# A change to a kernel

A Trainium2 kernel in Tile for eight cores. Each change is traced through the code before it is run; then its result is given, and at the end why.

## The inputs

From the reference program:

~~~python
D_MODEL = 2048
BATCH = 1
SEQ = 256
DEPTH = 1
CHUNK = 64
EPS = 1e-6
NEG_INF = -1e30
GMLP_BLOCK = 128
GMLP_GROUPS = 8
GMLP_WIDTH = 1024
GMLP_GROUP_DIM = GMLP_WIDTH // GMLP_GROUPS
ATT_HEADS = 16
ATT_HEAD_DIM = 64
ATT_WIDTH = ATT_HEADS * ATT_HEAD_DIM
LEFT_CHUNKS = 8
BAND = LEFT_CHUNKS + 1
MAX_REL = 256
N_BRANCH = 2
IN_COLS = 2 * GMLP_WIDTH + 3 * ATT_WIDTH + N_BRANCH * D_MODEL
N_GROUPS = 4
EXPERTS_PER_GROUP = 8
TOP_K = 2
D_EXPERT = 512
N_MOD = 6
kernel_name = 'hybrid_gmlp_bandattn_hmoe_adaln'
_drawn_inputs = setup_float32
def setup_float32(seed: int = 0) -> dict:
    key = jax.random.key(0)
    ks = jax.random.split(key, 24)
    f32 = jnp.float32
    L, D = DEPTH, D_MODEL
    def nrm(k, shape, scale):
        return jax.random.normal(k, shape, f32) * scale
    return {
        'x': nrm(ks[0], (BATCH, SEQ, D), 1.0),
        'c': nrm(ks[1], (BATCH, D), 1.0),
        'ada_w': nrm(ks[2], (L, D, N_MOD * D), 0.5 * D ** -0.5),
        'ada_b': nrm(ks[3], (L, N_MOD * D), 0.02),
        'norm1_g': 1.0 + nrm(ks[4], (L, D), 0.1),
        'w_in': nrm(ks[5], (L, D, IN_COLS), D ** -0.5),
        'gmlp_ln_g': 1.0 + nrm(ks[6], (L, GMLP_WIDTH), 0.1),
        'gmlp_ln_b': nrm(ks[7], (L, GMLP_WIDTH), 0.02),
        'gmlp_w_s': nrm(ks[8], (L, GMLP_GROUPS, GMLP_BLOCK, GMLP_BLOCK), GMLP_BLOCK ** -0.5),
        'gmlp_b_s': 1.0 + nrm(ks[9], (L, GMLP_GROUPS, GMLP_BLOCK), 0.1),
        'rel_bias': nrm(ks[10], (L, ATT_HEADS, 2 * MAX_REL + 1), 0.5),
        'w_branch_a': nrm(ks[11], (L, GMLP_WIDTH, D), GMLP_WIDTH ** -0.5),
        'w_branch_b': nrm(ks[12], (L, ATT_WIDTH, D), ATT_WIDTH ** -0.5),
        'w_out': nrm(ks[13], (L, D, D), D ** -0.5),
        'norm2_g': 1.0 + nrm(ks[14], (L, D), 0.1),
        'w_group': nrm(ks[15], (L, D, N_GROUPS), D ** -0.5),
        'w_expert': nrm(ks[16], (L, N_GROUPS, D, EXPERTS_PER_GROUP), D ** -0.5),
        'w1': nrm(ks[17], (L, N_GROUPS, EXPERTS_PER_GROUP, D, D_EXPERT), D ** -0.5),
        'w3': nrm(ks[18], (L, N_GROUPS, EXPERTS_PER_GROUP, D, D_EXPERT), D ** -0.5),
        'w2': nrm(ks[19], (L, N_GROUPS, EXPERTS_PER_GROUP, D_EXPERT, D), D_EXPERT ** -0.5),
        'final_g': 1.0 + nrm(ks[20], (D,), 0.1),
    }
def setup_float32(seed=0):
    import zlib
    import numpy as np
    out = dict(_drawn_inputs(seed))
    spreads = {}
    factors = {'ada_b': 2.756,
     'gmlp_ln_g': 4.019,
     'gmlp_ln_b': 30.306,
     'gmlp_b_s': 4.245,
     'rel_bias': 3.328}
    for name, (base, spread) in spreads.items():
        noise = np.random.default_rng([zlib.crc32(name.encode()), seed]).standard_normal(out[name].shape)
        drawn = base * np.exp(spread * noise) if base else spread * noise
        out[name] = jnp.asarray(drawn.astype(out[name].dtype))
    for name, factor in factors.items():
        out[name] = (out[name] * factor).astype(out[name].dtype)
    return out
def setup_inputs():
    return {k: jnp.asarray(v).astype(jnp.bfloat16) for k, v in setup_float32(0).items()}
~~~

## The kernel

This version passes the check below. Parts that the changes do not touch are left out, as marked.

~~~python
import contextlib
import concourse.bass as bass
from concourse import mybir
from concourse.masks import make_identity
from concourse.replica_groups import CoreAddress, get_dma_mask_from_physical, logical_to_physical_core_id
G = [list(range(8))]
F32 = mybir.dt.float32
BF = mybir.dt.bfloat16
ALU = mybir.AluOpType
AF = mybir.ActivationFunctionType
AX = mybir.AxisListType
EPS = 1e-6
DEPTH = 3
BUFS = 24
CAP = 128
WIN = 80
NEG = -1e30
def input_shard_spec():
    ax = ("core_a", "core_b", "hbm")
    pair = ("core_a", "core_b")
    return {
        "x": (None, "hbm", None),
        "norm2_g": (None, ax),
        "gmlp_ln_g": (None, pair),
        "gmlp_ln_b": (None, pair),
# ... lines 26 to 38 left out
class Stream:
    def __init__(self, tc, pool, bufs):
        self.tc, self.nc, self.pool, self.bufs = tc, tc.nc, pool, bufs
        self.srcs, self.tiles, self.used, self.gone, self.dmas = [], [], 0, set(), []
    def load(self, dst, src, depth=DEPTH):
        d = self.nc.sync.dma_start(out=dst, in_=src)
        if len(self.dmas) >= depth:
            self.tc.add_manual_dep(d.ins, self.dmas[-depth].ins.name, mybir.DependencyInfo(mybir.DependencyClass.Sync, mybir.DependencyReason.DATA), reason="queue depth")
        self.dmas.append(d)
    def add(self, shape, src, cut=1):
        self.srcs.append((shape, src, cut))
        return len(self.srcs) - 1
    def pump(self):
        while len(self.tiles) < len(self.srcs) and len(self.tiles) < self.used + self.bufs:
            shape, src, cut = self.srcs[len(self.tiles)]
            t = self.pool.tile(shape, BF, name=f"w{len(self.tiles)}", tag="w")
            n = shape[1] // cut
            for i in range(cut):
                if len(shape) == 4 and i:
                    for k in (0, 2):
                        self.load(t[:, i, k:k + 2], src[:, i, k:k + 2], DEPTH + 2)
                elif len(shape) == 4:
                    self.load(t[:, i], src[:, i], DEPTH + 1)
                else:
                    sl = slice(i * n, (i + 1) * n)
                    self.load(t[:, sl], src[:, sl])
            self.tiles.append(t)
    def get(self, i):
        assert i < len(self.tiles), (i, len(self.tiles))
        return self.tiles[i]
    def done(self, i):
        self.gone.add(i)
        while self.used in self.gone:
            self.used += 1
        self.pump()
def kernel(tc, ins, outs):
    nc = tc.nc
    out = outs[0]
    pid = nc.sync.partition_id()
    pv = nc.vector.partition_id()
    V, A, P_, GP = nc.vector, nc.scalar, nc.tensor, nc.gpsimd
    ET = mybir.EngineType
    with contextlib.ExitStack() as st:
        wpool = st.enter_context(tc.tile_pool(name="w", bufs=BUFS))
        sb = st.enter_context(tc.tile_pool(name="sb", bufs=1))
        ps = st.enter_context(tc.tile_pool(name="ps", bufs=8, space=bass.MemoryType.PSUM))
        st.enter_context(tc.manual_schedule(engines={ET.SP, ET.PE, ET.DVE, ET.Activation}))
        def T(shape, dt=F32, name=None, bufs=1, tag=None):
            return sb.tile(shape, dt, name=name, tag=tag or name, bufs=bufs)
        def PS(shape, dt=F32, name="p"):
            return ps.tile(shape, dt, name=name, tag="ps")
        def xchg(dst, src, name, rearrange=None):
            with tc.collective(replica_groups=G, shared_outs=[dst], sems=1, stream=name) as cc:
                (recv,) = cc.sems
                kw = {"rearrange": "R p S f -> S p R f"} if rearrange else {"repeat": "R p f -> S p R f"}
                cc.remote_dma_broadcast_einops(dst, src, remote_sem=recv, **kw)
                cc.wait_inc(recv, 16, acquire=[dst])
        PIECES = [range(i, i + 2) for i in (2, 0, 4, 6)]
        def spread(dst, src, name):
            with tc.collective(replica_groups=G, shared_outs=[dst[:]], sems=4, stream=name) as cc:
                sems = cc.sems
                for arm in tc.SwitchCoreId([ET.Pool], n=128):
                    me = arm.logical % 8
                    phys = [logical_to_physical_core_id(arm.logical - me + i, arm.node_id_4) for i in range(8)]
                    for recv, slots in zip(sems, PIECES):
                        taken, moves = 0, []
                        for i in slots:
                            r = (me // 2 ^ (3, 2, 1, 0)[i // 2]) * 2 + i % 2
                            reach = get_dma_mask_from_physical(phys[me], phys[r]) & ~taken
                            n = 4 if slots[0] < 4 else 8
                            free = [e for e in range(16) if reach >> e & 1][:n]
                            assert len(free) == n
                            mask = sum(1 << e for e in free)
                            taken |= mask
                            a = CoreAddress.from_physical(phys[r])
                            moves.append(bass.RemoteDMATransfer(dma_engine_mask=mask, srcs=[src[:, i]],
                                                                dsts=[bass.Dst(dst[:, r ^ me], rid=a.rid, pnc=a.pnc, write_sem=recv.sem)]))
                        cc.remote_dma_fused(moves)
                for recv, q, n in zip(sems, (4, 6, 2, 0), (8, 8, 16, 16)):
                    cc.wait_inc(recv, n, acquire=[dst[:, q:q + 2]])
        def swap(dst, src, name):
            with tc.collective(replica_groups=G, shared_outs=[dst], sems=1, stream=name) as cc:
                (recv,) = cc.sems
                for arm in tc.SwitchCoreId([ET.Pool], n=128):
                    me = arm.logical % 8
                    here, there = (logical_to_physical_core_id(arm.logical - me + i, arm.node_id_4) for i in (me, me ^ 1))
                    a = CoreAddress.from_physical(there)
                    mask = get_dma_mask_from_physical(here, there)
                    assert mask == 0xffff
                    cc.remote_dma_fused([bass.RemoteDMATransfer(dma_engine_mask=mask, srcs=[src], dsts=[bass.Dst(dst, rid=a.rid, pnc=a.pnc, write_sem=recv.sem)])])
                cc.wait_inc(recv, 16, acquire=[dst])
        def blocks(p):
            b = p // 2
            b1 = p // 4 * 2 + (b + 1) % 2
            return [(b1 + 2) % 4, (b + 2) % 4, b1, b]
        ws = Stream(tc, wpool, BUFS)
        x, ada, win = ins["x"], ins["ada_w"], ins["w_in"]
        xt = T([128, 2, 2048], BF, "xt", tag="b8", bufs=3)
        ws.load(xt[:, 0, :], x[0])
        def adat(part):
            c = bass.ds(pid * 256 + part * 2048, 256)
            return [ws.add([128, 8, 256], ada[0, h * 1024:(h + 1) * 1024, c].rearrange("(k p) f -> p k f", p=128)) for h in range(2)]
        odd = pid % 2
        def wcol(base, step):
            c = bass.ds((pid // 2) * 256 + base + odd * step, 256)
            return [ws.add([128, 8, 256], win[0, h * 1024:(h + 1) * 1024, c].rearrange("(k p) f -> p k f", p=128)) for h in range(2)]
        adaA = [adat(i) for i in range(2)]
        wv, wq, wk = wcol(1024, 3072), wcol(0, 2048), wcol(3072, 0)
        wgt = [ws.add([128, 8, 256], win[0, h * 1024:(h + 1) * 1024, bass.ds(pid * 256 + b, 256)].rearrange("(k p) f -> p k f", p=128))
               for b in (5120, 7168) for h in range(2)]
        wa = ws.add([128, 8, 256], ins["w_branch_a"][0].rearrange("(k p) f -> p k f", p=128))
        wb = ws.add([128, 8, 256], ins["w_branch_b"][0].rearrange("(k p) f -> p k f", p=128))
        wo = [ws.add([128, 8, 256], ins["w_out"][0, h * 1024:(h + 1) * 1024, :].rearrange("(k p) f -> p k f", p=128)) for h in range(2)]
        adaB = [adat(i) for i in range(2, 5)]
        adaC = [adat(5)]
        W1, W3, W2 = {}, {}, {}
        pblk = blocks(pid)
        def expert(d, name, g):
            if name != "w2":
                d[g] = [ws.add([128, 4, 512], ins[name][0, g, 0, h * 512:(h + 1) * 512, :].rearrange("(k p) f -> p k f", p=128)) for h in range(4)]
            else:
                d[g] = []
                for j in range(4):
                    cols = ins[name][0, g, 0, :, bass.ds(pblk[j] * 512, 512)]
                    if g == 3 and j == 3:
                        d[g].append(ws.add([128, 2, 4, 256], cols.rearrange("(k p) (c f) -> p c k f", p=128, c=2), 2))
                    else:
                        d[g].append(ws.add([128, 4, 512], cols.rearrange("(k p) f -> p k f", p=128), 2 if g == 3 and j == 2 else 1))
        for g in range(4):
            expert(W1, "w1", g)
            if g:
                expert(W2, "w2", g - 1)
            expert(W3, "w3", g)
        expert(W2, "w2", 3)
        ws.pump()
        rows = T([116, 128], BF, "rows")
        crow = T([16, 128], BF, "crow")
        A.dma_start(out=crow[:], in_=ins["c"][0].rearrange("(n f) -> n f", f=128))
        A.dma_start(out=rows[0:96, :], in_=ins["ada_b"][0].rearrange("(n f) -> n f", f=128))
        A.dma_start(out=rows[96:112, :], in_=ins["norm1_g"][0].rearrange("(n f) -> n f", f=128))
        A.dma_start(out=rows[112:114, :], in_=ins["norm2_g"][0].rearrange("(n f) -> n f", f=128))
        idf = T([128, 128], F32, "idf")
        make_identity(nc, idf[:])
        mhalf = T([128, 2], F32, "mhalf")
        GP.memset(mhalf[:], -0.5)
        one1 = T([128, 1], F32, "one1")
        V.memset(one1[:], 1.0)
        epsc = T([128, 1], F32, "epsc")
        V.memset(epsc[:], EPS)
        wsrc = T([128, 512], BF, "wsrc")
        V.memset(wsrc[:], 0.0)
        onesb = T([128, 128], BF, "onesb")
        V.memset(onesb[:], 1.0)
        eights = T([128, 128], BF, "eights")
        V.memset(eights[:], 640.0 / WIN)
        fives = T([128, 128], BF, "fives")
        V.memset(fives[:], 640.0 / CAP)
        onesf = T([128, 128], F32, "onesf")
        V.memset(onesf[:], 1.0)
        aT = [T([128, 4, 128], BF, f"aT{g}") for g in range(4)]
        for t in aT:
            V.memset(t[:], 0.0)
        S4 = T([64, 2, 4, 128], BF, "S4", tag="t2")
        V.memset(S4[:], 0.0)
        GP.affine_select(out=S4[:], in_=S4[:], compare_op=ALU.not_equal, fill=1.0, base=0, pattern=[[-128, 2], [1, 4], [-1, 128]], channel_multiplier=4)
        idb = T([128, 128], BF, "idb")
        V.tensor_copy(idb[:], idf[:])
        dum = T([128, 1], F32, "dum")
        A.activation(dum[:], one1[:], AF.Gelu)
        def rsqrt(dst, src):
            GP.tensor_tensor(out=dst, in0=src, in1=mhalf[:], op=ALU.pow)
        def warm(n):
            p = PS([128, 512], F32, "warm")
            for _ in range(n):
                P_.matmul(p[:], lhsT=wsrc[:, 0:128], rhs=wsrc[:], start=True, stop=True)
        pcT = PS([128, 16], BF, "pcT")
        P_.transpose(pcT[:], crow[:], idb[0:16, 0:16])
        th = T([128, 16], F32, "th")
        A.activation(th[:], pcT[:], AF.Tanh, scale=0.5)
        ch = T([128, 16], F32, "ch")
        V.tensor_scalar(ch[:], pcT[:], 0.5, None, op0=ALU.mult)
        cs = T([128, 16], BF, "cs")
        V.scalar_tensor_tensor(cs[:], in0=th[:], scalar=1.0, in1=ch[:], op0=ALU.add, op1=ALU.mult)
        rp = PS([128, 116], BF, "rp")
        P_.transpose(rp[:], rows[:], idb[0:116, 0:116])
        vecs = T([128, 116], F32, "vecs")
        V.tensor_copy(vecs[:, 0:114], rp[:, 0:114])
        abo = T([128, 6, 1, 2], F32, "abo")
        V.tensor_copy(abo[:], vecs[:, 0:96].rearrange("p (a s t) -> p a s t", a=6, s=8)[:, :, bass.ds(pv, 1), :])
        swap(xt[:, 1, :], xt[:, 0, :], "x")
        ss = T([128, 3], F32, "ss")
        scr = T([128, 2048], BF, "scr", tag="b4", bufs=4)
        scr1 = T([128, 1024], BF, "scr1", tag="b4", bufs=4)
        scr2 = T([128, 256], BF, "scr2")
        rin = T([128, 2], F32, "rin")
        rstd1 = T([128, 2], F32, "rstd1")
        xn = T([128, 2, 2048], BF, "xn", tag="b8", bufs=3)
        xo = T([128, 2, 256], BF, "xo")
        A.activation(scr[:], xt[:, 0, :], AF.Square, accum_out=ss[:, 0:1])
        A.activation(scr[:, 0:1024], xt[:, 1, 0:1024], AF.Square, accum_out=ss[:, 1:2])
        for tt in range(2):
            place = bass.ds(1 - pv % 2 if tt else pv % 2, 1)
            if tt:
                V.scalar_tensor_tensor(scr1[:], in0=xt[:, 1, 1024:], scalar=1.0, in1=xt[:, 1, 1024:], op0=ALU.mult, op1=ALU.mult, accum_out=ss[:, 2:3])
                V.tensor_tensor(out=ss[:, 1:2], in0=ss[:, 1:2], in1=ss[:, 2:3], op=ALU.add)
            V.tensor_scalar(rin[:, tt:tt + 1], ss[:, tt:tt + 1], 1.0 / 2048, EPS, op0=ALU.mult, op1=ALU.add)
            GP.tensor_tensor(out=rstd1[:, tt:tt + 1], in0=rin[:, tt:tt + 1], in1=mhalf[:, 0:1], op=ALU.pow)
            V.tensor_scalar(xn[:, place, :], xt[:, tt:tt + 1, :], rstd1[:, tt:tt + 1], None, op0=ALU.mult)
            V.tensor_copy(xo[:, place, :], xt[:, tt:tt + 1, bass.ds(pv * 256, 256)])
        def modulate(p, tiles, i, h):
            w = ws.get(tiles[i][h])
            for dt in range(2):
                for k in range(8):
                    P_.matmul(p[:, i, dt:dt + 1], lhsT=w[:, k, dt * 128:(dt + 1) * 128], rhs=cs[:, h * 8 + k:h * 8 + k + 1],
                              start=i == h == dt == k == 0, stop=i == len(tiles) - 1 and h == dt == 1 and k == 7)
            ws.done(tiles[i][h])
        def own(p, m0, name):
            n = p.shape[1]
            m = T([128, 2 * n], F32, name)
            V.tensor_tensor(out=m[:].rearrange("p (a t) -> p a t", t=2), in0=p[:], in1=abo[:, m0:m0 + n, 0, :], op=ALU.add)
            return m
        psA = PS([128, 2, 2], F32, "psA")
        hT0 = T([128, 16, 256], BF, "hT0", tag="b8", bufs=3)
        def xposes(q):
            tp = PS([128, 4, 256], BF, "tp")
            for j in range(4):
                for tt in range(2):
                    k = q * 4 + j
                    P_.transpose(tp[:, j, tt * 128:(tt + 1) * 128], xn[:, tt, k * 128:(k + 1) * 128], idb[:])
            if q % 2:
                A.copy(hT0[:, q * 4:q * 4 + 4, :], tp[:])
            else:
                V.tensor_copy(hT0[:, q * 4:q * 4 + 4, :], tp[:])
        modulate(psA, adaA, 0, 0)
        modulate(psA, adaA, 0, 1)
        modulate(psA, adaA, 1, 0)
        modulate(psA, adaA, 1, 1)
        mAs = own(psA, 0, "mAs")
        mAr = T([128, 8, 4], F32, "mAr")
        xchg(mAr[:], mAs[:], "modA")
        for q in range(4):
            xposes(q)
        wsp = T([64, 2, 2, 128], BF, "wsp")
        GP.dma_start(out=wsp[:], in_=ins["gmlp_w_s"][0].rearrange("g (p e) s -> p g e s", e=2))
        brow = T([1, 4, 256], BF, "brow")
        for i, src in enumerate((ins["gmlp_ln_g"][:, :], ins["gmlp_ln_b"][:, :], ins["gmlp_b_s"][0].rearrange("g t -> (g t)").unsqueeze(0), ins["final_g"][:].unsqueeze(0))):
            GP.dma_start(out=brow[:, i, :], in_=src)
        H = T([128, 4, 256], BF, "H", tag="s1")
        H32 = T([32, 4, 352], BF, "H32", tag="s5")
        rb = ins["rel_bias"][0, 0:4, :]
        GP.dma_start(out=H32[:], in_=bass.AP(rb.tensor, rb.offset + 129, [[1, 32], [513, 4], [1, 352]]))
        alt = T([128, 2, 8], F32, "alt")
        GP.memset(alt[:], 0.0)
        GP.memset(alt[:, 0, 0:8:2], 1.0)
        GP.memset(alt[:, 1, 1:8:2], 1.0)
        bitc = T([128, 6, 8], F32, "bitc")
        GP.memset(bitc[:], 0.0)
        for b in range(3):
            for i, v in ((b, 1.0), (3 + b, -1.0)):
                GP.memset(bitc[:, i, :].rearrange("p (h c l) -> p h c l", c=2, l=1 << b)[:, :, 1], v)
        J = T([128, 128], BF, "J")
        GP.memset(J[:], 0.0)
        GP.affine_select(out=J[:], in_=J[:], compare_op=ALU.not_equal, fill=1.0, base=-127, pattern=[[1, 128]], channel_multiplier=1)
        U = T([128, 128], BF, "U")
        GP.memset(U[:], 1.0)
        GP.affine_select(out=U[:], in_=U[:], compare_op=ALU.is_gt, fill=0.0, base=0, pattern=[[1, 128]], channel_multiplier=-1)
        iot = T([128, 128], BF, "iot")
        GP.iota(iot[:], pattern=[[1, 128]], base=1, channel_multiplier=0, allow_small_or_imprecise_dtypes=True)
        ball = T([128, 4, 256], BF, "ball")
        for i in range(2):
            p = PS([128, 512], F32, "pbr")
            P_.matmul(p[:], lhsT=onesb[0:1, :], rhs=brow[:, 2 * i:2 * i + 2, :], start=True, stop=True)
            A.copy(ball[:, 2 * i:2 * i + 2, :], p[:].rearrange("p (a b) -> p a b", a=2))
        lng, lnb, fgb = ball[:, 0, :], ball[:, 1, :], ball[:, 3, :]
        bsb = ball[:, 2, :].rearrange("p (g t) -> p g t", g=2)
        for i in range(2):
            p = PS([128, 2, 256], F32, "pH")
            for b in range(4):
                P_.matmul(p[32 * b:32 * b + 32], lhsT=idb[0:32, 0:32], rhs=H32[:, 2 * i:2 * i + 2, 32 * b:32 * b + 256], start=True, stop=True, tile_position=(0, 32 * b))
            A.copy(H[:, 2 * i:2 * i + 2, :], p[:])
        warm(5)
        mA = T([128, 32], F32, "mA")
        V.tensor_copy(mA[:].rearrange("p (a r t) -> p r a t", a=2, r=8), mAr[:].rearrange("p r (a t) -> p r a t", a=2))
        A1 = T([128, 16], F32, "A1")
        V.scalar_tensor_tensor(A1[:], in0=mA[:, 16:32], scalar=1.0, in1=vecs[:, 96:112], op0=ALU.add, op1=ALU.mult)
        hT = T([128, 16, 256], BF, "hT", tag="b8", bufs=3)
        for k in range(16):
            if k % 4 == 3:
                A.activation(hT[:, k, :], hT0[:, k, :], AF.Identity, bias=mA[:, k:k + 1], scale=A1[:, k:k + 1])
            else:
                V.tensor_scalar(hT[:, k, :], hT0[:, k, :], A1[:, k:k + 1], mA[:, k:k + 1], op0=ALU.mult, op1=ALU.add)
        role = T([128, 2, 1], F32, "role")
        V.tensor_copy(role[:], alt[:, :, bass.ds(pv, 1)])
        isg, isa = role[:, 0], role[:, 1]
        bits = T([128, 6, 1], F32, "bits")
        V.tensor_copy(bits[:], bitc[:, :, bass.ds(pv, 1)])
        vblk = blocks(pv)
        def tokmajor(w, tt):
            p = PS([128, 256], F32, "ptm")
            for k in range(16):
                P_.matmul(p[:], lhsT=hT[:, k, tt * 128:(tt + 1) * 128], rhs=ws.get(w[k // 8])[:, k % 8, :], start=k == 0, stop=k == 15)
            return p
        def chmajor(w, hf):
            p = PS([128, 256], F32, "pcm")
            for k in range(16):
                P_.matmul(p[:], lhsT=ws.get(w[k // 8])[:, k % 8, hf * 128:(hf + 1) * 128], rhs=hT[:, k, :], start=k == 0, stop=k == 15)
            return p
        def gone(w):
            for i in w:
                ws.done(i)
        vg = T([128, 2, 256], F32, "vg", tag="s2")
        vb = T([128, 2, 256], BF, "vb")
        lst = T([128, 2, 2], F32, "lst")
        for tt in range(2):
            p = tokmajor(wv, tt)
            A.activation(vg[:, tt, :], p[:], AF.Gelu, accum_out=lst[:, tt, 0:1])
# ... lines 355 to 376 left out
        QS = ((0, slice(0, 128)), (1, slice(128, 384)))
        def scores(h):
            hs = slice(h % 2 * 64, h % 2 * 64 + 64)
            sc = PS([128, 384], F32, "sc")
            for i, (q, kk, off) in enumerate(((0, 0, 0), (1, 0, 1), (1, 1, 0))):
                reg = sc[:, i * 128:(i + 1) * 128]
                P_.matmul(reg, lhsT=H[:, h, off * 128:(off + 1) * 128], rhs=J[:], start=True, stop=False)
                P_.matmul(reg, lhsT=qT[hs, h // 2, q * 128:(q + 1) * 128], rhs=kT[hs, h // 2, kk * 128:(kk + 1) * 128], start=False, stop=True)
            for qt, sl in QS:
                V.tensor_reduce(out=nmx[:, h, qt:qt + 1], in_=sc[:, sl], axis=AX.X, op=ALU.max, negate=True)
            for qt, sl in QS:
                A.activation(pex[:, h, sl], sc[:, sl], AF.Exp, bias=nmx[:, h, qt:qt + 1], accum_out=sme[:, h, qt:qt + 1])
        def probs(h):
            V.reciprocal(sme[:, h, :], sme[:, h, :])
            for qt, sl in QS:
                V.tensor_scalar(prb[:, h, sl], pex[:, h, sl], sme[:, h, qt:qt + 1], None, op0=ALU.mult)
        def turn(h):
            tpp = PS([128, 3, 128], BF, "tpp")
            for i in range(3):
                P_.transpose(tpp[:, i, :], prb[:, h, i * 128:(i + 1) * 128], idb[:])
            A.copy(pT[:, h], tpp[:])
        def gate(gi, dt):
            p = PS([128, 256], F32, "pg")
            for k in range(16):
                P_.matmul(p[:], lhsT=ws.get(wgt[gi * 2 + k // 8])[:, k % 8, dt * 128:(dt + 1) * 128], rhs=hT[:, k, :], start=k == 0, stop=k == 15)
            return p
        def values(hf):
            p = PS([128, 256], F32, "py")
            for h in (2 * hf, 2 * hf + 1):
                hs = slice(h % 2 * 64, h % 2 * 64 + 64)
                vs = slice(h * 64, h * 64 + 64)
                P_.matmul(p[hs, 0:128], lhsT=vb[:, 0, vs], rhs=pT[:, h, 0, :], start=True, stop=True)
                P_.matmul(p[hs, 128:256], lhsT=vb[:, 0, vs], rhs=pT[:, h, 1, :], start=True, stop=False)
                P_.matmul(p[hs, 128:256], lhsT=vb[:, 1, vs], rhs=pT[:, h, 2, :], start=False, stop=True)
            return p
        p = chmajor(wk, 0)
# ... lines 413 to 418 left out
        V.tensor_reduce(out=ls[:].rearrange("p a b -> p (a b)"), in_=lsr[:].rearrange("p r f -> p f r"), axis=AX.X, op=ALU.add)
        V.tensor_scalar(ls[:], ls[:], 1.0 / 1024, None, op0=ALU.mult)
        mu2 = T([128, 2], F32, "mu2")
        V.tensor_tensor(out=mu2[:], in0=ls[:, :, 0], in1=ls[:, :, 0], op=ALU.mult)
# ... lines 423 to 436 left out
        V.tensor_scalar(vg[:, 1, :], vg[:, 1, :], ls[:, 1, 0:1], rstdl[:, 1:2], op0=ALU.subtract, op1=ALU.mult)
        GP.tensor_tensor(out=vg[:, 1, :], in0=vg[:, 1, :], in1=lng, op=ALU.mult)
        GP.tensor_tensor(out=vn[:, 1, :], in0=vg[:, 1, :], in1=lnb, op=ALU.add)
        V.scalar_tensor_tensor(vg[:, 0, :], in0=vg[:, 0, :], scalar=ls[:, 0, 0:1], in1=lng, op0=ALU.subtract, op1=ALU.mult)
        V.scalar_tensor_tensor(vn[:, 0, :], in0=vg[:, 0, :], scalar=rstdl[:, 0:1], in1=lnb, op0=ALU.mult, op1=ALU.add)
        WT = T([128, 2, 128], BF, "WT")
        wtp = PS([128, 2, 2, 64], BF, "wtp")
        for g in range(2):
            for e in range(2):
                P_.transpose(wtp[:, g, e, :], wsp[:, g, e, :], idb[0:64, 0:64])
        V.tensor_copy(WT[:].rearrange("p g (t e) -> p g e t", e=2), wtp[:])
        V.memset(WT[64:128, :, 0:64], 0.0)
# ... lines 449 to 457 left out
        for g in range(2):
            pm = PS([128, 2, 128], F32, "pm")
            for nb in range(2):
                P_.matmul(pm[:, nb, :], lhsT=vn[:, nb, g * 128:(g + 1) * 128], rhs=WT[:, g, :], start=True, stop=True)
            V.tensor_tensor(out=yt[:, g, :].rearrange("p (a b) -> p a b", a=2), in0=pm[:], in1=bsb[:, g:g + 1, :].to_broadcast([128, 2, 128]), op=ALU.add)
        yr = []
# ... lines 464 to 471 left out
        Wg = T([64, 4, 4], BF, "Wg")
        GP.dma_start(out=Wg[:], in_=ins["w_group"][0].rearrange("(p e) f -> p e f", e=4))
        We = T([64, 4, 4, 8], BF, "We")
        for g in range(4):
            GP.dma_start(out=We[:, g], in_=ins["w_expert"][0, g].rearrange("(p e) f -> p e f", e=4))
        for dt in range(2):
            p = gate(1, dt)
# ... lines 479 to 489 left out
        def branch(w, which, dt):
            p = PS([128, 256], F32, "pb")
            for i in range(8):
                hf, j = i // 4, i % 4
                k = j * 2 + hf
                P_.matmul(p[:], lhsT=w[:, k, dt * 128:(dt + 1) * 128], rhs=yr[hf][:, j * 2 + which, :], start=i == 0, stop=i == 7)
            return p
# ... lines 497 to 502 left out
        ws.done(wb)
        for dt in range(2):
            p = branch(ws.get(wa), 0, dt)
            V.scalar_tensor_tensor(t2[:, dt, :], in0=tg[:, dt, :], scalar=1.0, in1=p[:], op0=ALU.add, op1=ALU.mult)
            V.tensor_tensor(out=pre[:, dt * 256:(dt + 1) * 256], in0=t1[:, dt, :], in1=t2[:, dt, :], op=ALU.add)
        ws.done(wa)
        prer = T([128, 8, 512], BF, "prer", tag="b8", bufs=3)
        xchg(prer[:], pre[:], "pre")
        xoT = T([128, 2, 256], F32, "xoT")
        pxo = PS([128, 2, 256], BF, "pxo")
        for dt in range(2):
            for tt in range(2):
                P_.transpose(pxo[:, dt, tt * 128:(tt + 1) * 128], xo[:, tt, dt * 128:(dt + 1) * 128], idb[:])
        V.tensor_copy(xoT[:], pxo[:])
        psB = PS([128, 3, 2], F32, "psB")
        for i in range(3):
            for h in range(2):
                modulate(psB, adaB, i, h)
        mB = own(psB, 2, "mB")
        def wout(dt):
            p = PS([128, 256], F32, "po")
            for k in range(16):
                P_.matmul(p[:], lhsT=ws.get(wo[k // 8])[:, k % 8, dt * 128:(dt + 1) * 128],
                          rhs=prer[:, k // 2, (k % 2) * 256:(k % 2) * 256 + 256], start=k == 0, stop=k == 15)
            return p
        po = [wout(dt) for dt in range(2)]
        ws.done(wo[0])
        ws.done(wo[1])
        g1h = T([128, 2], F32, "g1h")
        V.tensor_scalar(g1h[:], mB[:, 0:2], 0.5, None, op0=ALU.mult)
        A2 = T([128, 2], F32, "A2")
        V.scalar_tensor_tensor(A2[:], in0=mB[:, 4:6], scalar=1.0, in1=vecs[:, 112:114], op0=ALU.add, op1=ALU.mult)
        WrA = T([128, 2, 36], BF, "WrA")
        for dt in range(2):
            V.tensor_scalar(WrA[:, dt, :], Wr[:, dt, :], A2[:, dt:dt + 1], None, op0=ALU.mult)
        lgs = T([128, 75], F32, "lgs")
        x2T = T([128, 2, 256], F32, "x2T", tag="s4")
        x2b = T([128, 2, 256], BF, "x2b")
        sq = T([128, 2, 256], BF, "sq", tag="vb")
        for dt in range(2):
            V.scalar_tensor_tensor(x2T[:, dt, :], in0=po[dt][:], scalar=g1h[:, dt:dt + 1], in1=xoT[:, dt, :], op0=ALU.mult, op1=ALU.add)
            A.copy(x2b[:, dt, :], x2T[:, dt, :])
            V.tensor_tensor(out=sq[:, dt, :], in0=x2T[:, dt, :], in1=x2T[:, dt, :], op=ALU.mult)
        s2b = T([128, 2], BF, "s2b")
        V.tensor_copy(s2b[:], mB[:, 2:4])
        pc = PS([36, 1], F32, "pc")
        for dt in range(2):
            P_.matmul(pc[:], lhsT=Wr[:, dt, :], rhs=s2b[:, dt:dt + 1], start=dt == 0, stop=dt == 1)
        V.memset(lgs[:, 74:75], 0.0)
        V.tensor_copy(lgs[0:36, 74:75], pc[:])
        pl = PS([128, 2, 37], F32, "pl")
        for tt in range(2):
            for dt in range(2):
                P_.matmul(pl[:, tt, 0:36], lhsT=x2b[:, dt, tt * 128:(tt + 1) * 128], rhs=WrA[:, dt, :], start=dt == 0, stop=dt == 1)
            for dt in range(2):
                P_.matmul(pl[:, tt, 36:37], lhsT=sq[:, dt, tt * 128:(tt + 1) * 128], rhs=onesb[:, 0:1], start=dt == 0, stop=dt == 1)
        V.tensor_copy(lgs[:, 0:74], pl[:].rearrange("p a b -> p (a b)"))
        lgr = T([128, 8, 75], F32, "lgr", tag="s5")
        xchg(lgr[:], lgs[:], "lg")
        px2 = PS([128, 2, 256], F32, "px2")
        for tt in range(2):
            for dt in range(2):
                P_.transpose(px2[:, tt, dt * 128:(dt + 1) * 128], x2T[:, dt, tt * 128:(tt + 1) * 128], idf[:])
        x2 = T([128, 2, 256], F32, "x2")
        A.copy(x2[:], px2[:])
# ... lines 568 to 576 left out
        V.tensor_reduce(out=lg[:], in_=lgr[:].rearrange("p r f -> p f r"), axis=AX.X, op=ALU.add)
# ... lines 578 to 582 left out
        cdg = T([36, 36], F32, "cdg")
        V.tensor_scalar(cdg[:], idf[0:36, 0:36], lg[0:36, 74:75], None, op0=ALU.mult)
        pC36 = PS([128, 36], F32, "pC36")
        P_.matmul(pC36[:], lhsT=onesf[0:36, :], rhs=cdg[:], start=True, stop=True)
        warm(8)
        L = T([128, 2, 36], F32, "L")
# ... lines 589 to 593 left out
        V.tensor_reduce(out=gmx[:], in_=L[:, :, 0:4], axis=AX.X, op=ALU.max)
        pen = T([128, 2, 4], F32, "pen")
        V.tensor_tensor(out=pen[:], in0=L[:, :, 0:4], in1=gmx[:].to_broadcast([128, 2, 4]), op=ALU.is_ge)
        V.tensor_scalar(pen[:], pen[:], 1.0, 1e30, op0=ALU.subtract, op1=ALU.mult)
        em = T([128, 2, 4, 8], F32, "em")
        V.tensor_tensor(out=em[:], in0=L[:, :, 4:36].rearrange("p t (g e) -> p t g e", g=4), in1=pen[:].unsqueeze(3).to_broadcast([128, 2, 4, 8]), op=ALU.add)
# ... lines 600 to 604 left out
        V.tensor_tensor(out=sel[:], in0=emf, in1=top[:, :, 1:2].to_broadcast([128, 2, 32]), op=ALU.is_ge)
        sel4 = sel[:].rearrange("p t (g e) -> p t g e", g=4)
        pp = PS([128, 2, 4, 8], F32, "pp")
        for tt in range(2):
# ... lines 609 to 611 left out
            for tj in range(2):
                for g in range(3):
                    mms.append((pp[:, tt, g + 1:4, :], onesb, sel4[:, tj, g:g + 1, :].to_broadcast([128, 3 - g, 8])))
            for i, (o, l, r) in enumerate(mms):
                P_.matmul(o, lhsT=l[:], rhs=r, start=i == 0, stop=i == len(mms) - 1)
        pn = PS([128, 40], F32, "pn")
        for i, (o, l, r) in enumerate([(pn[:, 0:32], eights, sel[:, tt, :]) for tt in range(2)]
                                      + [(pn[:, 32:40], fives, sel4[:, tt, g]) for tt in range(2) for g in range(4)]):
            P_.matmul(o, lhsT=l[:], rhs=r, start=i == 0, stop=i == 9)
# ... lines 621 to 624 left out
        V.tensor_reduce(out=posm[:].rearrange("p (t e) -> p t e", t=2), in_=pos4[:].rearrange("p t g e -> p t e g"), axis=AX.X, op=ALU.max)
# ... lines 626 to 634 left out
        for hf in range(2):
            for dt in range(2):
# ... lines 637 to 640 left out
                if dt:
                    A.activation(xd[:, hf * 4:hf * 4 + 4, dt, :], p[:], AF.Identity, bias=mB[:, 2 + dt:3 + dt], scale=A2[:, dt:dt + 1])
                else:
                    V.tensor_scalar(xd[:, hf * 4:hf * 4 + 4, dt, :], p[:], A2[:, dt:dt + 1], mB[:, 2 + dt:3 + dt], op0=ALU.mult, op1=ALU.add)
        warm(13)
        XT = T([128, 8, 256], BF, "XT", tag="b4", bufs=4)
        xchg(XT[:], xd[:].rearrange("p s a b -> p s (a b)"), "xd", True)
        def gate2():
            mC = T([128, 16], F32, "mC", bufs=2)
            V.tensor_copy(mC[:], mCr[:].rearrange("p r f -> p (r f)"))
            return mC
        def combine(name):
            E = T([128, 2, 36], F32, "E" + name)
# ... lines 654 to 665 left out
            cmf = T([128, 2, 4, 1], F32, "cmf" + name)
            V.tensor_copy(cmf[:], cmb[:].rearrange("p t (g e) -> p t g e", g=4)[:, :, :, bass.ds(pv, 1)])
            return cmf
        def spill():
            room = [T([128, 2, 2048], BF, f"room{i}", tag="b8", bufs=3) for i in range(3)]
            def W(i, n):
                return room[i // 2][:, i % 2, :].rearrange("p (a b) -> p a b", a=n)
            wi = 0
            mC = gate2()
            g2o = T([128, 2], F32, "g2o")
            V.tensor_copy(g2o[:], mC[:, bass.ds(pv * 2, 2)])
            g2 = T([128, 256], F32, "g2b")
            p = PS([128, 256], F32, "pg2")
            for dt in range(2):
                dg = T([128, 128], F32, "dg")
                V.tensor_scalar(dg[:], idf[:], g2o[:, dt:dt + 1], None, op0=ALU.mult)
                P_.matmul(p[:, dt * 128:(dt + 1) * 128], lhsT=onesf[:], rhs=dg[:], start=True, stop=True)
            V.tensor_copy(g2[:], p[:])
            cmo = T([128, 2, 4], BF, "cmo")
# ... lines 685 to 689 left out
            for half in range(2):
                GP.iota(io2[:], pattern=[[1, 128]], base=half * CAP + 1, channel_multiplier=0, allow_small_or_imprecise_dtypes=True)
                Pm2 = W(0, 16).rearrange("p (t r) f -> p t r f", t=2)
                for tt in range(2):
# ... lines 694 to 696 left out
                for hf in range(2):
                    for dt in range(2):
                        p = PS([128, 4, 128], F32, "pd2")
                        for tt in range(2):
                            P_.matmul(p[:].rearrange("p a b -> p (a b)"), lhsT=xs[:, tt, dt * 128:(dt + 1) * 128],
                                      rhs=Pm2[:, tt, hf * 4:hf * 4 + 4, :].rearrange("p a b -> p (a b)"), start=tt == 0, stop=tt == 1)
                        V.tensor_scalar(xd2[:, hf * 4:hf * 4 + 4, dt, :], p[:], A2[:, dt:dt + 1], mB[:, 2 + dt:3 + dt], op0=ALU.mult, op1=ALU.add)
                XT2 = W(2, 8)
                xchg(XT2, xd2.rearrange("p s a b -> p s (a b)"), f"xd2{half}", True)
                V.tensor_copy(Po2[:], Pm2[:, :, bass.ds(pv, 1), :])
                pcw2 = PS([128, 4], F32, "pcw2")
                for tt in range(2):
# ... lines 709 to 711 left out
                for q in range(2):
                    tp2 = PS([128, 4, 2, 128], BF, "tp3")
                    for r in range(4):
                        for tt in range(2):
                            P_.transpose(tp2[:, r, tt, :], Pm2[:, tt, q * 4 + r, :], idb[:])
                    V.tensor_copy(PT2[:, q * 4:q * 4 + 4], tp2[:])
                Y2 = [PS([128, 512], F32, f"Z{n}") for n in range(4)]
                for g in range(4):
                    pu2 = []
                    for w in ("w1", "w3"):
                        p = PS([128, 512], F32, "up2")
                        for h in range(4):
                            t = W(4 + wi % 2, 4)
                            wi += 1
                            GP.dma_start(out=t, in_=ins[w][0, g, 0, h * 512:(h + 1) * 512, :].rearrange("(k p) f -> p k f", p=128))
                            for j in range(4):
                                k = h * 4 + j
# ... lines 729 to 735 left out
                    for j in range(4):
                        P_.transpose(tpa[:, j, :], act2[:, j * 128:(j + 1) * 128], idb[:])
                    aT2 = prb[:].rearrange("p a b -> p (a b)")[:, 0:512].rearrange("p (k f) -> p k f", k=4)
                    V.tensor_copy(aT2, tpa[:])
                    for k in range(4):
                        t = W(4 + wi % 2, 1)[:, 0, :]
                        wi += 1
                        GP.dma_start(out=t, in_=ins["w2"][0, g, 0, k * 128:(k + 1) * 128, :])
                        for n in range(4):
                            P_.matmul(Y2[n][:], lhsT=aT2[:, k, :], rhs=t[:, n * 512:(n + 1) * 512], start=g == 0 and k == 0, stop=g == 3 and k == 3)
# ... lines 746 to 748 left out
                yrv2 = W(2, 8)
                xchg(yrv2, ysd2, f"y2{half}", True)
                for tt in range(2):
                    pz2 = PS([128, 256], F32, "pz2")
# ... lines 753 to 757 left out
        owned = T([128, 4], F32, "owned")
        V.tensor_scalar(owned[:].unsqueeze(2), pn[:, 0:32].rearrange("p (g e) -> p g e", g=4)[:, :, bass.ds(pv, 1)], WIN / 640.0, None, op0=ALU.mult)
        keep = T([128, 1], F32, "keep")
        V.memset(keep[:], 1.0)
# ... lines 762 to 774 left out
        Po = T([128, 2, 1, 128], BF, "Po")
        V.tensor_copy(Po[:], Pm[:, :, bass.ds(pv, 1), :])
        PoC = T([128, 2, 4, 128], BF, "PoC", tag="s1")
        for tt in range(2):
# ... lines 779 to 792 left out
        def slotweights():
            pcw = PS([128, 4, 128], F32, "pcw")
            for tt in range(2):
                P_.matmul(pcw[:], lhsT=onesb[:], rhs=PoC[:, tt], start=tt == 0, stop=tt == 1)
            cwB = T([128, 4, 128], F32, "cwB", tag="s2")
            V.tensor_copy(cwB[:], pcw[:])
            return cwB
        YC = ((0, 512), (512, 512), (1024, 512), (1536, 256), (1792, 256))
        Y = [PS([128, n], F32, f"Y{c}") for c, n in YC]
        for g in range(4):
            first = nc.values_load(nums[0:1, g - 1:g], engines=(ET.PE, ET.DVE), min_val=0, max_val=CAP - WIN) if g else 0
            win = bass.ds(first, WIN)
            def up(wt, name):
                p = PS([128, 4, WIN], F32, name)
                for k in range(16):
                    for f in range(4):
                        P_.matmul(p[:, f, :], lhsT=ws.get(wt[k // 4])[:, k % 4, f * 128:(f + 1) * 128],
                                  rhs=XT[:, k // 2, bass.ds(first + (k % 2) * 128, WIN)], start=k == 0 and f == 0, stop=k == 15 and f == 3)
                    if k % 4 == 3:
                        ws.done(wt[k // 4])
                return p
# ... lines 814 to 816 left out
            if g == 0:
                cwB = slotweights()
                PT = T([128, 8, 2, 128], BF, "PT", tag="b4", bufs=4)
                for q in range(2):
                    tp2 = PS([128, 4, 2, 128], BF, "tp2")
                    for r in range(4):
                        for tt in range(2):
                            P_.transpose(tp2[:, r, tt, :], Pq[:, tt, q * 4 + r, :], idb[:])
                    V.tensor_copy(PT[:, q * 4:q * 4 + 4], tp2[:])
            V.tensor_tensor(out=sa[:], in0=sa[:], in1=cwB[:, g:g + 1, win].to_broadcast([128, 4, WIN]), op=ALU.mult)
# ... lines 827 to 834 left out
            if g == 1:
                mC = gate2()
                g2f = T([128, 2048], BF, "g2f")
                mCb = T([128, 16], BF, "mCb")
                for j, b in enumerate(vblk):
                    V.tensor_copy(mCb[:, 4 * j:4 * j + 4], mC[:, bass.ds(b * 4, 4)])
                for n in range(4):
                    p = PS([128, 512], F32, "pg2")
                    for i in range(4):
                        P_.matmul(p[:, i * 128:(i + 1) * 128], lhsT=mCb[:, n * 4 + i:n * 4 + i + 1].to_broadcast([128, 128]), rhs=idb[:], start=True, stop=True)
                    A.copy(g2f[:, n * 512:(n + 1) * 512], p[:])
                x2h = [T([128, 2, 256], BF, f"x2h{i}", tag=("yy", "vn")[i]) for i in range(2)]
# ... lines 847 to 853 left out
        PZ = [PS([128, 256], F32, "pz") for tt in range(2)]
        for i, (y, (c, n)) in enumerate(zip(Y, YC)):
            if i == 0:
                for tt in range(2):
                    for j, h in enumerate(x2h):
                        P_.matmul(PZ[tt][:], lhsT=idb[:], rhs=h[:, tt, :], start=j == 0, stop=False)
            w = ws.get(W2[3][min(i, 3)])
            for k in range(4):
# ... lines 862 to 874 left out
        HALF = (slice(0, 128), slice(128, 256))
        with tc.collective(replica_groups=G, shared_outs=[finr[:], fsr[:]], sems=5, stream="fin") as cc:
            sems = cc.sems
            def send(dst, src, sem):
                cc.remote_dma_broadcast_einops(dst, src, remote_sem=sem, repeat="R p f -> S p R f")
# ... lines 880 to 898 left out
        def norm(tt):
            V.tensor_reduce(out=sf[:, tt, 0:1], in_=fsr[:, tt].rearrange("p r f -> p f r"), axis=AX.X, op=ALU.add)
            A.activation(sf[:, tt, 1:2], sf[:, tt, 0:1], AF.Sqrt, scale=1.0 / 2048, bias=epsc[:])
        norm(0)
        for tt in range(2):
            V.reciprocal(sf[:, tt, 1:2], sf[:, tt, 1:2])
            A.activation(ot[:, tt, 7:8], finr[:, tt, 7:8], AF.Copy, scale=sf[:, tt, 1:2])
            for c0, c1, c2, eng in ((0, 4, 4, nc.sync), (4, 7, 8, A)) if tt else ((0, 2, 2, nc.sync), (2, 4, 4, nc.sync), (4, 7, 8, A)):
                V.tensor_scalar(ot[:, tt, c0:c1], finr[:, tt, c0:c1], sf[:, tt, 1:2], None, op0=ALU.mult)
                eng.dma_start(out=out[0, tt * 128:tt * 128 + 128, c0 * 256:c2 * 256], in_=ot[:, tt, c0:c2].rearrange("p r f -> p (r f)"))
# ... lines 909 to 911 left out
~~~

## The check

Each version is built for the chip and then run in the instruction-level simulator with its race detector on. The run must end, and the outputs must be finite and agree with the reference within bounds. A version can fail by a data race, a semaphore race, a deadlock, NaN or inf, wrong values, a read of memory that it has not written, or a refusal by the build. The simulator fills memory that was never written with NaN and refuses most reads of bytes that still belong to an earlier tile. Tile gives a tile its slot at its first write; tiles of one tag take their slots in the order in which the code first writes them, while other ready work may be reordered; a deadlock over slots is found when the kernel is built.

## Change 1, to the kernel above

~~~diff
--- before.py
+++ after.py
@@ -135,6 +135,8 @@
         x, ada, win = ins["x"], ins["ada_w"], ins["w_in"]
         xt = T([128, 2, 2048], BF, "xt", tag="b8", bufs=3)
         ws.load(xt[:, 0, :], x[0])
+        rows = T([30, 128], BF, "rows")
+        nc.sync.dma_start(out=rows[0:12, :].rearrange("(a t) f -> a t f", t=2), in_=ins["ada_b"][0].rearrange("(a n f) -> a n f", a=6, f=128)[:, bass.ds(pid * 2, 2), :])
         def adat(part):
             c = bass.ds(pid * 256 + part * 2048, 256)
             return [ws.add([128, 8, 256], ada[0, h * 1024:(h + 1) * 1024, c].rearrange("(k p) f -> p k f", p=128)) for h in range(2)]
@@ -171,12 +173,10 @@
             expert(W3, "w3", g)
         expert(W2, "w2", 3)
         ws.pump()
-        rows = T([116, 128], BF, "rows")
         crow = T([16, 128], BF, "crow")
         A.dma_start(out=crow[:], in_=ins["c"][0].rearrange("(n f) -> n f", f=128))
-        A.dma_start(out=rows[0:96, :], in_=ins["ada_b"][0].rearrange("(n f) -> n f", f=128))
-        A.dma_start(out=rows[96:112, :], in_=ins["norm1_g"][0].rearrange("(n f) -> n f", f=128))
-        A.dma_start(out=rows[112:114, :], in_=ins["norm2_g"][0].rearrange("(n f) -> n f", f=128))
+        A.dma_start(out=rows[12:28, :], in_=ins["norm1_g"][0].rearrange("(n f) -> n f", f=128))
+        A.dma_start(out=rows[28:30, :], in_=ins["norm2_g"][0].rearrange("(n f) -> n f", f=128))
         idf = T([128, 128], F32, "idf")
         make_identity(nc, idf[:])
         mhalf = T([128, 2], F32, "mhalf")
@@ -203,6 +203,9 @@
         GP.affine_select(out=S4[:], in_=S4[:], compare_op=ALU.not_equal, fill=1.0, base=0, pattern=[[-128, 2], [1, 4], [-1, 128]], channel_multiplier=4)
         idb = T([128, 128], BF, "idb")
         V.tensor_copy(idb[:], idf[:])
+        upper = T([16, 32], BF, "upper")
+        V.memset(upper[:], 0.0)
+        V.tensor_copy(upper[:, 16:32], idf[0:16, 0:16])
         dum = T([128, 1], F32, "dum")
         A.activation(dum[:], one1[:], AF.Gelu)
         def rsqrt(dst, src):
@@ -219,12 +222,11 @@
         V.tensor_scalar(ch[:], pcT[:], 0.5, None, op0=ALU.mult)
         cs = T([128, 16], BF, "cs")
         V.scalar_tensor_tensor(cs[:], in0=th[:], scalar=1.0, in1=ch[:], op0=ALU.add, op1=ALU.mult)
-        rp = PS([128, 116], BF, "rp")
-        P_.transpose(rp[:], rows[:], idb[0:116, 0:116])
-        vecs = T([128, 116], F32, "vecs")
-        V.tensor_copy(vecs[:, 0:114], rp[:, 0:114])
-        abo = T([128, 6, 1, 2], F32, "abo")
-        V.tensor_copy(abo[:], vecs[:, 0:96].rearrange("p (a s t) -> p a s t", a=6, s=8)[:, :, bass.ds(pv, 1), :])
+        rp = PS([128, 30], BF, "rp")
+        P_.transpose(rp[:], rows[:], idb[0:30, 0:30])
+        vecs = T([128, 30], F32, "vecs")
+        V.tensor_copy(vecs[:], rp[:])
+        abo = vecs[:, 0:12].rearrange("p (a t) -> p a t", t=2)
         swap(xt[:, 1, :], xt[:, 0, :], "x")
         ss = T([128, 3], F32, "ss")
         scr = T([128, 2048], BF, "scr", tag="b4", bufs=4)
@@ -255,7 +257,7 @@
         def own(p, m0, name):
             n = p.shape[1]
             m = T([128, 2 * n], F32, name)
-            V.tensor_tensor(out=m[:].rearrange("p (a t) -> p a t", t=2), in0=p[:], in1=abo[:, m0:m0 + n, 0, :], op=ALU.add)
+            V.tensor_tensor(out=m[:].rearrange("p (a t) -> p a t", t=2), in0=p[:], in1=abo[:, m0:m0 + n, :], op=ALU.add)
             return m
         psA = PS([128, 2, 2], F32, "psA")
         hT0 = T([128, 16, 256], BF, "hT0", tag="b8", bufs=3)
@@ -284,9 +286,9 @@
         for i, src in enumerate((ins["gmlp_ln_g"][:, :], ins["gmlp_ln_b"][:, :], ins["gmlp_b_s"][0].rearrange("g t -> (g t)").unsqueeze(0), ins["final_g"][:].unsqueeze(0))):
             GP.dma_start(out=brow[:, i, :], in_=src)
         H = T([128, 4, 256], BF, "H", tag="s1")
-        H32 = T([32, 4, 352], BF, "H32", tag="s5")
+        H16 = T([16, 4, 368], BF, "H16", tag="s5")
         rb = ins["rel_bias"][0, 0:4, :]
-        GP.dma_start(out=H32[:], in_=bass.AP(rb.tensor, rb.offset + 129, [[1, 32], [513, 4], [1, 352]]))
+        GP.dma_start(out=H16[:], in_=bass.AP(rb.tensor, rb.offset + 129, [[1, 16], [513, 4], [1, 368]]))
         alt = T([128, 2, 8], F32, "alt")
         GP.memset(alt[:], 0.0)
         GP.memset(alt[:, 0, 0:8:2], 1.0)
@@ -314,13 +316,14 @@
         for i in range(2):
             p = PS([128, 2, 256], F32, "pH")
             for b in range(4):
-                P_.matmul(p[32 * b:32 * b + 32], lhsT=idb[0:32, 0:32], rhs=H32[:, 2 * i:2 * i + 2, 32 * b:32 * b + 256], start=True, stop=True, tile_position=(0, 32 * b))
+                for e, w in enumerate((idb[0:16, 0:32], upper[:])):
+                    P_.matmul(p[32 * b:32 * b + 32], lhsT=w, rhs=H16[:, 2 * i:2 * i + 2, 32 * b + 16 * e:32 * b + 16 * e + 256], start=e == 0, stop=e == 1, tile_position=(0, 32 * b))
             A.copy(H[:, 2 * i:2 * i + 2, :], p[:])
         warm(5)
         mA = T([128, 32], F32, "mA")
         V.tensor_copy(mA[:].rearrange("p (a r t) -> p r a t", a=2, r=8), mAr[:].rearrange("p r (a t) -> p r a t", a=2))
         A1 = T([128, 16], F32, "A1")
-        V.scalar_tensor_tensor(A1[:], in0=mA[:, 16:32], scalar=1.0, in1=vecs[:, 96:112], op0=ALU.add, op1=ALU.mult)
+        V.scalar_tensor_tensor(A1[:], in0=mA[:, 16:32], scalar=1.0, in1=vecs[:, 12:28], op0=ALU.add, op1=ALU.mult)
         hT = T([128, 16, 256], BF, "hT", tag="b8", bufs=3)
         for k in range(16):
             if k % 4 == 3:
@@ -531,7 +534,7 @@
         g1h = T([128, 2], F32, "g1h")
         V.tensor_scalar(g1h[:], mB[:, 0:2], 0.5, None, op0=ALU.mult)
         A2 = T([128, 2], F32, "A2")
-        V.scalar_tensor_tensor(A2[:], in0=mB[:, 4:6], scalar=1.0, in1=vecs[:, 112:114], op0=ALU.add, op1=ALU.mult)
+        V.scalar_tensor_tensor(A2[:], in0=mB[:, 4:6], scalar=1.0, in1=vecs[:, 28:30], op0=ALU.add, op1=ALU.mult)
         WrA = T([128, 2, 36], BF, "WrA")
         for dt in range(2):
             V.tensor_scalar(WrA[:, dt, :], Wr[:, dt, :], A2[:, dt:dt + 1], None, op0=ALU.mult)
~~~

### Trace

1. The hunks, in order.
 - a: `rows` becomes `[30, 128]` BF and is made early. A sync-queue DMA fills `rows[0:12, :]`, viewed as `(a t) f -> a t f`, from a `pid`-indexed slice of `ada_b`.
 - b: the Activation-queue load of 96 `ada_b` rows goes. `norm1_g` moves to rows 12:28 and `norm2_g` to 28:30.
 - c: a new tile `upper`, `[16, 32]` BF, is written by VectorE.
 - d: `rp` is `[128, 30]`, and `vecs` is `[128, 30]`, copied whole. `abo` becomes a view of `vecs`.
 - e: `own` indexes `abo` with three dims.
 - f: `H32 [32, 4, 352]` becomes `H16 [16, 4, 368]`, still tag `s5`.
 - g: each `pH` quadrant takes two matmuls in place of one.
 - h: `A1` reads `vecs[:, 12:28]`.
 - i: `A2` reads `vecs[:, 28:30]`.

2. Source of the new DMA. `ada_b[0]` has 6 * 2048 = 12288 elements, so `(a n f)` with a=6, f=128 gives n=16. The slice `bass.ds(pid * 2, 2)` covers n 0:2 on core 0, 6:8 on core 3 and 14:16 on core 7, all inside 16. The shape is `[6, 2, 128]`, and the destination is `[6, 2, 128]` too. `pid` comes from `nc.sync.partition_id()` and the DMA is issued on `nc.sync`, so the register belongs to the issuing engine. The dtype is BF on both sides, so there is no cast.

3. Are the values the old ones? The old `abo[:, a, 0, t]` was column `a*16 + pv*2 + t` of the transposed 96 rows. The new row `2a + t` holds n = `pid*2 + t` of part a, which is row `a*16 + pid*2 + t`. For core 3, a=2, t=1, both give row 39. For core 7, a=5, t=1, both give 95.

4. Destination addressing. Does `rows[0:12, :].rearrange("(a t) f -> a t f", t=2)` break the partition rule? In units of one 128-element row, its dims are [2 rows, 6], [1 row, 2], [1 element, 128]. The second dim steps a whole partition. The Trainium skill, "DMA: Bandwidth & Descriptors", warns that an SBUF-side pattern whose non-leading dim steps partitions builds and runs but mis-addresses, because the partition is taken from dim 0 only. Taken literally, t=0 lands in partitions 0, 2, ..., 10, and t=1 lands 256 bytes further along those same partitions, past the tile. Partitions 1, 3, ..., 11 would stay unwritten, and `V.tensor_copy(vecs[:], rp[:])` would carry whatever they hold into the modulation vectors.

5. Does that literal form have to reach the instruction? The page's example `(k p) f -> p k f` reorders the partitions and cannot be folded. This one keeps the order: a has step 2 rows and t has step 1 row with count 2, so the two fold exactly into one dim [1 row, 12]. The destination is then `[12, 128]` with the partition in dim 0 alone. On the source side a steps 2048 and t steps 128, so t folds with f into `[6, 256]`. Both sides walk the same 1536 elements in the same order. The page describes the sides as separate access patterns, and names a DRAM-to-DRAM DMA whose two sides' dims were split differently. Whether the printed pattern is folded before it is lowered is builder behaviour that the code does not show. This stays the open risk.

6. Writers of `rows` before the transpose. Rows 0:12 come from sync, 12:28 is 16 rows of `norm1_g` and 28:30 is two rows of `norm2_g`, whose shard holds 2048/8 = 256 elements. Given the fold, all 30 rows are written, unlike the former tile, whose rows 114 and 115 had no writer in the printed lines. The three DMAs write disjoint rows of one tracked tile, and the transpose names all of `rows[:]`, so it depends on every one of them.

7. The sync queue. The new DMA follows `ws.load(xt[:, 0, :], x[0])` and precedes `ws.pump()`. It waits on nothing, since it is the tile's first write in its own tag. It is not appended to `self.dmas`, so the depth indices of `Stream.load` do not shift. No cycle arises from it.

8. The transpose. `rows[:]` has 30 partitions, the identity is `idb[0:30, 0:30]`, and the output is `[128, 30]` BF, 60 bytes in one bank. The Trainium skill, "PSUM — Partial Sum Buffer", says that 2-byte transposes write slots in pairs; 30 is even with unit step, so each element lands at its own address. VectorE reads BF from PSUM and writes F32 to SBUF, which that page allows.

9. Readers of `vecs` and `abo`. `abo` is `[128, 6, 2]`. For `psA`, `own(psA, 0, ...)` takes `[128, 2, 2]`; for `psB`, `abo[:, 2:5, :]` is `[128, 3, 2]`. The output view `p (a t)` matches both, and only one tensor input lies in PSUM. Columns 12:28 match the 16 columns of `A1`, and 28:30 match the two of `A2`. No printed line still uses a four-dim `abo`.

10. `H16` bounds. The read starts at offset 129 with dims [1, 16], [513, 4], [1, 368]. The last index inside a head is 129 + 15 + 367 = 511, below 513. The old last index was 129 + 31 + 351 = 511.

11. `upper`. VectorE zeroes it, then copies `idf[0:16, 0:16]` with a cast into columns 16:32. Both writers are VectorE writes to a tracked tile, `idf` is already written, and both operands start in quadrant 0. Column 16+m then selects row m, and columns 0:16 are zero.

12. The `pH` loop by hand. For i=0, b=0, e=0 the weights `idb[0:16, 0:32]` put H16 row m at output m, columns 0:256, and zero at outputs 16:32. With e=1, `upper` puts H16 row m at output 16+m, columns 16:272, that is index 129 + m + 16 + j, which is what row 16+m held before. At b=1 the starts are 32 and 48. At b=3 they are 96 and 112, ending at 368, the tile's edge.

13. Accumulation there. `start=e == 0` clears bits in one bank for the quadrant written, and `e == 1` adds over the same 32 partitions and 512 columns. The next b is another quadrant, so its clear leaves the earlier sums alone. Each value is x plus 0 in fp32, exact. K = 16 at rows 0:16 with output at 32b fits tile position (0, 32b): the row comes from start partition 0 and the column from the output. The b tiles share one row tile, so no collision between row tiles arises.

14. Space and tag `s5`. `H16` takes 2944 bytes a partition against 2816; `lgr` takes 2400. `vecs` drops by 344 bytes and the old `abo` by 48, while `upper` adds 64. The total shrinks. `H16` still enters `s5` at the place where `H32` did, so the order of first writes is the same.

15. Weighing. The indices, shapes, bounds and accumulation all close. The riskiest access is the split-partition destination of step 4. If lowered as printed, it would be refused or would leave odd rows unwritten. It closes through the order-preserving fold of `(a t)` into 12 consecutive partitions (step 5). The forecast is a pass, with real doubt left on that line.

Verdict before the run: it passes the check (chance of passing: 60 in 100).

### Result

The version read memory that it had not written, or went out of bounds.

~~~text
concourse.bass_interp.WorkerFailure: Worker process crashed during simulation: 2 (exit code 1), 3 (exit code 1), 4 (exit code 1), 5 (exit code 1), 6 (exit code 1), 7 (exit code 1)
Worker 2 raised ValueError: rows_111: access pattern [[256, 6], [1, 256]] at element offset 0, with 2-byte elements, spans bytes [0, 512) of each partition, counted from the tensor's first byte there, but the tensor's bytes there are [0, 256). On trn2 a run past the end does not wrap into the next partition: it lands on whatever is allocated after the tensor in the same one. Keep the access inside the tensor, or allocate one tensor that covers the whole range
(The other workers' errors are in this exception's `raised`, and on stderr.)
~~~

## Trying a fix

Step 4 found this fault. In the message's `[[256, 6], [1, 256]]`, 256 elements step two rows and t is merged into f: 512 bytes in a 256-byte row of `rows`. Each DMA needs consecutive partitions in dim 0, so one DMA per t fills six rows.

~~~diff
--- before.py
+++ after.py
@@ -137,5 +137,6 @@
         ws.load(xt[:, 0, :], x[0])
         rows = T([30, 128], BF, "rows")
-        nc.sync.dma_start(out=rows[0:12, :].rearrange("(a t) f -> a t f", t=2), in_=ins["ada_b"][0].rearrange("(a n f) -> a n f", a=6, f=128)[:, bass.ds(pid * 2, 2), :])
+        for t in range(2):
+            nc.sync.dma_start(out=rows[6 * t:6 * t + 6, :], in_=ins["ada_b"][0].rearrange("(a w) -> a w", a=6)[:, bass.ds(pid * 256 + t * 128, 128)])
         def adat(part):
             c = bass.ds(pid * 256 + part * 2048, 256)
@@ -227,5 +228,5 @@
         vecs = T([128, 30], F32, "vecs")
         V.tensor_copy(vecs[:], rp[:])
-        abo = vecs[:, 0:12].rearrange("p (a t) -> p a t", t=2)
+        abo = vecs[:, 0:12].rearrange("p (t a) -> p a t", t=2)
         swap(xt[:, 1, :], xt[:, 0, :], "x")
         ss = T([128, 3], F32, "ss")
~~~

Each destination is now `[6, 128]`, one row per partition, and each source ends at or below 7 * 256 + 256 = 2048 in its part. Row 6t + a becomes column 6t + a, which the new `abo` view names as a, t. One small DMA is added and no space. The `upper` matmuls with K = 16 have not been shown to run, since the first fault may have hidden a second, but their arithmetic holds. A pass is likely. Chance of passing: 85 in 100.

The patched version passed the check.

The run confirms that the two plain destinations and the re-ordered `abo` pass together; neither was tested alone, and the patched version was not run on a chip. The patch cures the fault and keeps the change, giving up the single `ada_b` DMA. "Each DMA needs consecutive partitions in dim 0" is too strong: the rule used in step 4 asks that only dim 0 step partitions, whatever rows that dim names. The split by t is not the only one either: one DMA per part, into two consecutive rows, keeps to the rule as well.

## Why change 1 failed

The deciding rule stands in the message and on the Trainium skill's DMA page: the partition comes from dim 0 alone, and a run past the row's end stays in the same partition. On a chip such a DMA builds, runs and mis-addresses. The passing kernel was protected because it loaded `rows[0:96, :]` as plain partition-by-row data and picked each core's columns later, from `vecs`.

The trace in hindsight. Step 4 predicted the misplaced run; step 5 then set it aside as an open risk. Its fold of a with t was assumed: no printed line performs it, and the `rearrange` asks for the opposite.

The same step folded t with f on the source. The destination's t and f fold equally well, since f is 128 elements long and t steps 128. The source's a step of 2048 cannot merge with its t step of 128, so the `[12, 128]` destination and the `[6, 256]` source of step 5 differ in shape, though both hold 1536 elements.

Step 6's "Given the fold, all 30 rows are written" and step 15's closing fall with it. The bounds of step 10 and the sums of steps 12 and 13 hold.

To carry over. When a DMA's SBUF side splits the partition axis by `rearrange`, check that only dim 0 steps partitions. Do not close the case on an assumed fold: an inner partition step may merge with the row into a run past the tile's end.
